# Two-layer modulated trunk: attention and linear-recurrent mixers between gated feed-forward blocks

A Trainium2 kernel in Tile, and a series of changes to it. Each change is traced through the code, then its result is given.

Each of two layers runs a feed-forward block, a mixer and a second feed-forward block over the residual `hT`; every block's input is normalised and modulated by columns of `modT`. Weights come from HBM through `nc.sync.dma_start` into the four `raw` slots of `rawp`, are split by `wsplit` into a high and a low part in the four `whi` and `wlo` slots, and are multiplied on TensorE into the PSUM pools `mm` and `aux`, four banks each. Many of the modulation columns are made in rounds: `mod_round_dve` accumulates 512 columns on VectorE into `acc`, and its `onehot` matmuls reduce them over the partitions. These rounds are generators that `fill` steps in between the blocks' own work, with `acc` in the pool that `hidp[0]` names when the round begins. Tile orders everything through tile slots and tracked reads and writes, and a pool opened after another has closed reuses its memory.

## The inputs

The reference program's inputs, by name, type and shape:

~~~text
x: float32 [1, 256, 1024]
c: float32 [1, 1024]
ctx: float32 [1, 256, 1024]
c_ctx: float32 [1024]
mod_w: float32 [2, 1024, 9216]
mod_b: float32 [2, 9216]
norm_g: float32 [2, 3, 1024]
ffn_w13: float32 [2, 2, 1024, 5632]
ffn_w2: float32 [2, 2, 2816, 1024]
ab_w_in: float32 [1, 1024, 1792]
ab_gate_norm_g: float32 [1, 512]
ab_spatial_w: float32 [1, 8, 128, 128]
ab_spatial_b: float32 [1, 8, 128]
ab_q_norm_g: float32 [1, 64]
ab_k_norm_g: float32 [1, 64]
ab_w_out: float32 [1, 1024, 1024]
ml_w_in: float32 [1, 1024, 3104]
ml_conv_w: float32 [1, 3, 1024]
ml_gate_b: float32 [1, 32]
ml_out_norm_g: float32 [1, 1024]
ml_w_out: float32 [1, 1024, 1024]
final_norm_g: float32 [1024]
~~~

## The kernel

This version passes the check below. Parts that the changes do not touch are left out, as marked.

~~~python
from contextlib import ExitStack
import concourse.bass as bass
import concourse.tile as tile
from concourse import mybir
from concourse.masks import make_identity
from concourse._compat import with_exitstack
F32 = mybir.dt.float32
F32R = mybir.dt.float32r
AF = mybir.ActivationFunctionType
ALU = mybir.AluOpType
AX = mybir.AxisListType
PSUM = bass.MemoryType.PSUM
P = 128
D = 1024
KD = D // P
T = 512
HT = 256
FH = 2816
KF = FH // P
EPS = 1e-6
HD = 64
LEAD = 60
GROUPED = 400
FILL = ((2.8, 1.2), (2.1, 1.2), (2.8, 1.2))
GROUPS = (((6, 10),), ((0, 4), (6, 10), (10, 12), (12, 16), (16, 18)))
LATROUND = (1, 10)
MIXDIRECT = {0: (10, 11), 3: (12, 13), 6: (14, 15), 9: (16, 17)}
SOFF = 2
FILLODD = range(9, 33)
NWH = 4
NSIL = 3
CHUNKS = ((0, 12), (12, 22))
CHUNKS = ((0, 12), (12, 22))
MAXG = 12
POKES = (1, 3)
RAWPOKES = (8, 16)
AHEAD = 2
OUT_STEPS = {6: 2, 7: 2, 8: 2}
# ... lines 39 to 66 left out
):
# ... lines 68 to 72 left out
    const = ctx.enter_context(tc.tile_pool(name="const", bufs=1))
    zp = ctx.enter_context(tc.tile_pool(name="zp", bufs=1))
    rawp = ctx.enter_context(tc.tile_pool(name="rawp", bufs=4))
    whp = ctx.enter_context(tc.tile_pool(name="whp", bufs=NWH))
    tmp = ctx.enter_context(tc.tile_pool(name="tmp", bufs=2))
    mm = ctx.enter_context(tc.tile_pool(name="mm", bufs=4, space=PSUM))
    aux = ctx.enter_context(tc.tile_pool(name="aux", bufs=4, space=PSUM))
    def bank(name="ps"):
        return mm.tile([P, 512], F32, tag="mm", name=name)
    def abank(name="pa"):
        return aux.tile([P, 512], F32, tag="aux", name=name)
    def wraw(src, k0, nk, c0, ncol, p=None):
        raw = (p or rawp).tile([P, 2048], F32, tag="raw", name="raw", bufs=7 if p else 4)
        v = raw[:, : nk * ncol].rearrange("p (k c) -> p k c", c=ncol)
        nc.sync.dma_start(
            out=v,
            in_=src[k0 * P : (k0 + nk) * P, c0 : c0 + ncol].rearrange("(k p) c -> p k c", p=P),
        )
        return v
    def wsplit(view, a, b):
        hi_t, lo_t = (whp.tile([P, 1024], F32R, tag=tg, name=tg) for tg in ("whi", "wlo"))
# ... lines 94 to 102 left out
    def tr(out_ps, in_sb, n=P):
        pe.transpose(out_ps, in_sb, ident[:n, :n])
# ... lines 105 to 108 left out
    ident = const.tile([P, P], F32, name="ident")
    make_identity(nc, ident)
    ones = const.tile([P, P], F32, name="ones")
    dve.memset(ones, 1.0)
    onehot = const.tile([P, MAXG + 31], F32, name="onehot")
    dve.memset(onehot, 0.0)
    dve.memset(onehot[:, MAXG - 1 : MAXG], 1.0)
    mhalf = const.tile([P, 16], F32, name="mhalf")
    dve.memset(mhalf, -0.5)
    xstack = ctx.enter_context(ExitStack())
    xin = xstack.enter_context(tc.tile_pool(name="xin", bufs=4))
    hT = const.tile([P, KD, T], F32, name="hT")
    def load_x(t):
        src = x[0] if t < 2 else cx[0]
        xt = xin.tile([P, D], F32, tag="xt", name="xt")
        nc.sync.dma_start(out=xt, in_=src[(t % 2) * P : (t % 2 + 1) * P, :])
        return xt
    def load_mod(k):
        raw = xin.tile([P, KD, 2, P], F32, tag="raw", name="mod0", bufs=7)
# ... lines 128 to 133 left out
    crow = xin.tile([16, P], F32, tag="crow", name="crow", bufs=1)
# ... lines 135 to 138 left out
    rows = xin.tile([84, P], F32, tag="rows", name="rows", bufs=1)
# ... lines 140 to 144 left out
    for l in range(2):
        br = xin.tile([72, P], F32, tag="brows", name="brows", bufs=2)
        nc.sync.dma_start(out=br, in_=mod_b[l].rearrange("(r p) -> r p", p=P))
        brs.append(br)
    stat = const.tile([P, 4], F32, name="stat")
    s_st = const.tile([P, KD, SOFF + 32], F32, name="s_st")
    dve.memset(s_st, 0.0)
    def token_tile(t):
        xt = xts[t]
        sq = xin.tile([P, D], F32, tag="raw", name="sq", bufs=7)
# ... lines 155 to 169 left out
    cols = const.tile([P, 84], F32, name="cols")
# ... lines 171 to 174 left out
    modb = const.tile([P, 2, 72], F32, name="modb")
# ... lines 176 to 182 left out
    modT = [const.tile([P, 72, 2], F32, name=f"modT{l}") for l in range(2)]
# ... lines 184 to 197 left out
    def mod_out(k, ps):
        sb = xin.tile([P, P], F32, tag="mod_sb", name="mod_sb", bufs=1)
# ... lines 200 to 202 left out
        part = tmp.tile([P, 2, 2], F32, tag="mod_part", name="mod_part")
# ... lines 204 to 206 left out
        dve.tensor_tensor(modT[0][:, k : 2 * KD : KD, :], pv[:, 1], part, op=ALU.add)
    filler = []
    group = {}
    current = [None]
    turn = [None]
    hidp = [None]
    until = [(1, 17)]
    def mod_round_dve(l, r, hp):
        nv = 1 if (l, r) >= LATROUND else 2
        acc = (
            hp.tile([P, 1024], F32, tag="a2", name="mod_acc", bufs=2)
            if until[0][1] < 18
            else hp.tile([P, 512], F32, tag="mod_acc", name="mod_acc", bufs=1)
        )[:, : nv * 512].rearrange("p (v c) -> p v c", v=nv)
        for kh in range(2):
            raw = wraw(mod_w[l], 4 * kh, 4, r * 512, 512)
            for k in range(4):
                for v in range(nv):
                    s1 = s_st[:, 4 * kh + k, SOFF + v : SOFF + v + 1]
                    if kh == 0 and k == 0:
                        dve.tensor_scalar(acc[:, v], raw[:, k], s1, None, op0=ALU.mult)
                    else:
                        dve.scalar_tensor_tensor(acc[:, v], raw[:, k], s1, acc[:, v], op0=ALU.mult, op1=ALU.add)
                    if nv == 2 and v == 1 or nv == 1 and k % 2 == 1:
                        yield
        r0, n = next((a, b - a) for a, b in GROUPS[l] if a <= r < b)
        m = r - r0
        if m == 0:
            group["ps"] = abank("mod_ps")
        ps = group["ps"]
        with tc.high_priority(offset=GROUPED):
            for j in range(4):
                pe.matmul(
                    ps[32 * j : 32 * (j + 1), : nv * P],
                    onehot[:, MAXG - 1 - m : MAXG + 31 - m],
                    acc[:, :, j * P : (j + 1) * P],
                    start=(m == 0),
                    stop=(m == n - 1),
                    tile_position=(0, 32 * j),
                )
        if m < n - 1:
            return
        sb = tmp.tile([P, T], F32, tag="sil", name="mod_sb2", bufs=NSIL)
        act.copy(sb[:, : nv * P], ps[:, : nv * P])
        pt = abank("modT_ps")
        o = slice(4 * r0, 4 * (r0 + n))
        for v in range(nv):
            tr(pt[:, v * P : (v + 1) * P], sb[:, v * P : (v + 1) * P])
        for v in range(nv):
            dve.tensor_tensor(
                modT[l][:, o, v].rearrange("p (i j) -> p i j", j=4),
                pt[:, v * P : (v + 1) * P].rearrange("p (j i) -> p i j", j=4)[:, :n],
                modb[:, l, o].rearrange("p (i j) -> p i j", j=4),
                op=ALU.add,
            )
    def mod_direct(l, rounds):
        n = len(rounds)
        ps = abank("mdir_ps")
        for m, r in enumerate(rounds):
            if m:
                yield
            raws = [wraw(mod_w[l], 4 * kh, 4, r * 512, 512) for kh in range(2)]
            for i in range(2):
                for j in range(4):
                    k = 2 * j + i
                    pe.matmul(
                        ps[32 * j : 32 * (j + 1), :],
                        s_st[:, k, SOFF - 2 * m : SOFF + 32 - 2 * m],
                        raws[k // 4][:, k % 4],
                        start=(m == 0 and i == 0),
                        stop=(m == n - 1 and i == 1),
                        tile_position=(0, 32 * j),
                    )
        yield
        sb = tmp.tile([P, T], F32, tag="sil", name="mdir_sb", bufs=NSIL)
        act.copy(sb, ps)
        pt = abank("mdirT_ps")
        for b in range(4):
            tr(pt[:, b * P : (b + 1) * P], sb[:, b * P : (b + 1) * P])
        red = tmp.tile([P, 4, 4], F32, tag="mod_red", name="mod_red", bufs=1)
        dve.tensor_reduce(
            red, pt.rearrange("p (b j c) -> p b c j", b=4, j=4)[:, :, :4], axis=AX.X, op=ALU.add
        )
        o = slice(4 * rounds[0], 4 * (rounds[0] + n))
        dve.tensor_tensor(
            modT[l][:, o].rearrange("p (m b) v -> p m b v", b=4),
            red.rearrange("p b (m v) -> p m b v", v=2),
            modb[:, l, o].rearrange("p (m b) -> p m b", b=4).unsqueeze(3).to_broadcast([P, n, 4, 2]),
            op=ALU.add,
        )
    def fill(n=1, more=True):
        for _ in range(n):
            while True:
                if current[0] is None:
                    if not filler or filler[0] > until[0]:
                        return
                    turn[0] = filler.pop(0)
                    current[0] = mod_round_dve(*turn[0], hidp[0])
                with tc.high_priority(offset=LEAD):
                    done = next(current[0], "end") == "end"
                if done:
                    current[0] = None
                    if n == 1 and not more:
                        return
                    continue
                break
    def mvec(l, v):
        end = next((b for a, b in GROUPS[l] if a <= 2 * v + 1 < b), 0) - 1
        if end < 0:
            return modT[l][:, v * 8 : (v + 1) * 8, :]
        while current[0] is not None or filler:
            nxt_round = turn[0] if current[0] is not None else filler[0]
            if nxt_round > (l, end):
                break
            fill(1)
        return modT[l][:, v * 8 : (v + 1) * 8, :]
    def new_z(n=T):
        return tuple(zp.tile([P, KD, T + 2], F32R, tag=tag, name=tag)[:, :, :n] for tag in ("zhi", "zlo"))
    def stats_from(acc, half):
        part, last = acc["sum"], acc["last"][half]
        st = abank("st_ps")
        for t in range(2):
            c0 = half * HT + t * P
            pe.matmul(st[:, t : t + 1], part[:, c0 : c0 + P], ones[:, 0:1], start=True, stop=False)
            pe.matmul(st[:, t : t + 1], last[:, t * P : (t + 1) * P], ones[:, 0:1], start=False, stop=True)
        return st[:, 0:2]
    pend = []
    def poke():
        if pend:
            pend.pop(0)()
    def settle():
        while pend:
            poke()
    def rstd(ssq):
        rs = tmp.tile([P, 2], F32, tag="rs", name="rs")
        rstd_of(rs, ssq, 1.0 / D)
        return rs
    def spread(rs):
        bc = abank("bc_ps")
        for t in range(2):
            dg = tmp.tile([P, P], F32, tag="diag", name="diag")
# ... lines 348 to 350 left out
    def norm_z(l, i, half, bc, A, ks, z):
        B = mvec(l, 3 * i)
        sl = slice(half * HT, (half + 1) * HT)
        for k in ks:
            t = tmp.tile([P, HT], F32, tag="nt", name="nt", bufs=3)
# ... lines 356 to 381 left out
    def new_A(l, i):
        A = tmp.tile([P, KD, 2], F32, tag="normA", name="normA")
        norm_A(A, l, i, slice(0, KD))
        return A
    def resid(acc, d, ps, c0, n, gate):
        for half in range(2):
            a, b = max(c0, half * HT), min(c0 + n, (half + 1) * HT)
            if a >= b:
                continue
            dve.scalar_tensor_tensor(
                hT[:, d, a:b],
                ps[:, a - c0 : b - c0],
                gate[:, d, half : half + 1],
                hT[:, d, a:b],
                op0=ALU.mult,
                op1=ALU.add,
            )
        if acc is None:
            return
        part = acc["sum"]
        if d == 0:
            act.activation(part[:, c0 : c0 + n], hT[:, d, c0 : c0 + n], AF.Square)
        elif d < KD - 1:
            sq = tmp.tile([P, T], F32, tag="sil", name="sq", bufs=NSIL)
            act.activation(sq[:, :n], hT[:, d, c0 : c0 + n], AF.Square)
            dve.tensor_tensor(part[:, c0 : c0 + n], part[:, c0 : c0 + n], sq[:, :n], op=ALU.add)
        else:
            sq = tmp.tile([P, HT], F32, tag="sil", name="sqlast", bufs=NSIL)
            act.activation(sq[:, :n], hT[:, d, c0 : c0 + n], AF.Square)
            acc["last"][c0 // HT] = sq
    def new_acc():
        return {"sum": tmp.tile([P, T], F32, tag="acc", name="acc", bufs=1), "last": {}}
    class Next:
        def __init__(self, l, i, halves=2):
            self.l, self.i, self.halves = l, i, halves
            self.z = None
# ... lines 418 to 421 left out
        def feature(self, d):
            if self.halves == 2:
                return
            if self.z is None:
                self.prep()
                B = mvec(self.l, 3 * self.i)[:, :, 0:1].to_broadcast([P, KD, 2])
# ... lines 428 to 431 left out
            t = tmp.tile([P, HT], F32, tag="nt", name="nt", bufs=3)
# ... lines 433 to 435 left out
        def half(self, acc, half):
            if half >= self.halves:
                return
            self.prep()
            got = {}
            def stats():
                got["rs"] = rstd(stats_from(acc, half))
            def scale():
                bc = spread(got["rs"])
                if self.halves == 1:
                    self.bc = hidp[0].tile([P, HT], F32, name="bcs")
                    act.copy(self.bc, bc[:, :HT])
                norm_z(self.l, self.i, half, bc, self.A, range(KD), self.z)
            pend.extend([stats, scale])
    class Final:
        def __init__(self):
            self.hg = None
            self.ps = {}
        def feature(self, d):
            if self.hg is None:
                self.hg = zp.tile([P, KD, T + 2], F32, tag="zhi", name="hg")
                self.ot = zp.tile([P, KD, T + 2], F32, tag="zlo", name="ot")
            dve.tensor_scalar(self.hg[:, d, :HT], hT[:, d, :HT], fing[:, d : d + 1], None, op0=ALU.mult)
        def turn(self, hf):
            for t in range(2):
# ... lines 461 to 463 left out
                self.ps[hf, t] = pt
        def finish(self, acc):
            rs = rstd(stats_from(acc, 0))
            self.turn(1)
            for hf in range(2):
                for t in range(2):
                    o = self.ot[:, hf * 2 + t, :512]
                    if t == 0:
                        act.activation(o, self.ps[hf, t], AF.Copy, scale=rs[:, t : t + 1])
                    else:
                        dve.tensor_scalar(o, self.ps[hf, t], rs[:, t : t + 1], None, op0=ALU.mult)
                    nc.sync.dma_start(out=out[0, t * P : (t + 1) * P, hf * 512 : (hf + 1) * 512], in_=o)
    def ffn(l, i, z, N, parts, nxt, fill13=0, fill2=0, first=None, raw=None, final=None):
        acc = new_acc()
        nf = [0.0]
        def tick(n):
            nf[0] += n
            while nf[0] >= 1.0:
                nf[0] -= 1.0
                fill(1)
        with tc.tile_pool(name=f"hid{l}{i}", bufs=1) as hp:
            hidp[0] = hp
            hh = hp.tile([P, KF, N], F32R, name="hh")
            hl = hp.tile([P, KF, N], F32R, name="hl")
            def hidden(f, pg, pu):
                sil = tmp.tile([P, T], F32, tag="sil", name="sil", bufs=NSIL)
# ... lines 490 to 493 left out
            def hidden_raw(f, pg, pu):
                col = hp.tile([P, 2], F32, tag="col", name="col", bufs=2)
                gu = hp.tile([P, 2, HT], F32, tag="gu", name="gu", bufs=2)
# ... lines 497 to 499 left out
                sil = tmp.tile([P, T], F32, tag="sil", name="sil", bufs=NSIL)
# ... lines 501 to 504 left out
            for cc in range(KF // 2):
# ... lines 506 to 547 left out
                else:
                    for j in range(2):
# ... lines 550 to 552 left out
                        for r in (rg, ru):
                            wh, wl = wsplit(r[:, :, j * P : (j + 1) * P], KD, P)
                            ps = abank("ps") if raw is not None and cc == 1 else bank()
                            for k in range(KD):
                                mm3(ps[:, :N], wh[:, k], wl[:, k], z[0][:, k, :N], z[1][:, k, :N], k == 0, k == KD - 1)
# ... lines 558 to 560 left out
            gate = tmp.tile([P, KD, 2], F32, tag="gate", name="gate")
            dve.tensor_scalar(gate[:, :, 0:1], mvec(l, 2 + 6 * i)[:, :, 0:1], 0.5, None, op0=ALU.mult)
            for dp in range(KD // 2):
                last = dp == KD // 2 - 1
                for half, (c0, c1) in enumerate([(0, HT), (HT, T)] if last and N == T else [(0, N)]):
                    pss = [bank() for _ in range(2)]
                    for k0, nk in ((0, 8), (8, 7), (15, 7)):
                        if final is not None and last and k0 == 15:
                            final.turn(0)
                        r = wraw(w2[l, i], k0, nk, dp * 256, 256)
                        for j in range(2):
                            wh, wl = wsplit(r[:, :, j * P : (j + 1) * P], nk, P)
                            for k in range(nk):
                                kk = k0 + k
                                if half == 1 and j == 0 and kk in (2, 6):
                                    poke()
# ... lines 577 to 579 left out
                                )
                        if not last:
                            tick(fill2)
                        elif half == 0 and k0 == 0:
                            while current[0] is not None or (until[0] == (0, 9) and filler and filler[0] <= until[0]):
                                fill(1, more=False)
                    for j in range(2):
                        resid(acc, dp * 2 + j, pss[j][:, c0:c1], c0, c1 - c0, gate)
                        if final is not None:
                            final.feature(dp * 2 + j)
                    if last and nxt is not None:
                        nxt.half(acc, half)
            if final is not None:
                final.finish(acc)
    def ffn512(l, i, z, nxt, rates, first=None, direct=None):
        acc = new_acc()
        nf = [0.0]
        W = w13[l, i]
        def tick(n):
            nf[0] += n
            while nf[0] >= 1.0:
                nf[0] -= 1.0
                fill(1)
        with tc.tile_pool(name=f"hid{l}{i}", bufs=1) as hp:
            hidp[0] = hp
            nh = max(b - a for a, b in CHUNKS)
            hh = hp.tile([P, nh, T], F32R, name="hh")
            hl = hp.tile([P, nh, T], F32R, name="hl")
            lat, ctx = slice(0, HT), slice(HT, T)
            lo4, hi4 = slice(0, 4), slice(4, 8)
            B = {"B11": (lo4, lat), "B21": (hi4, lat), "B22": (hi4, ctx), "T1": (lo4, ctx)}
            mov = {n: (z[0][:, ks, ts], z[1][:, ks, ts]) for n, (ks, ts) in B.items()}
            for n in ("T2", "T3", "T4"):
                mov[n] = tuple(hp.tile([P, 4, HT], F32R, name=f"{n}{p}") for p in "hl")
            zf = {}
            def split_to(dst, src):
                act.copy(dst[0], src)
                dve.tensor_tensor(dst[1], src, dst[0].bitcast(F32), op=ALU.subtract)
            def z_sum(t, n, ts):
                for m, ks in enumerate((lo4, hi4)):
                    dve.tensor_tensor(t[:, 4 * m : 4 * m + 4], z[0][:, ks, ts].bitcast(F32), z[1][:, ks, ts].bitcast(F32), op=ALU.add)
            def z_tile(name):
                zf[name] = rawp.tile([P, KD, HT], F32, tag="raw", name=name, bufs=4)
                return zf[name]
# ... lines 624 to 641 left out
            def src(cc, u, kh):
                c0 = (1 - u) * FH + cc * 256
                return W[kh * 512 : (kh + 1) * 512, c0 : c0 + 256].rearrange("(k p) c -> p k c", p=P)
            def half_tile(t, n):
                return t[:, n * 1024 : (n + 1) * 1024].rearrange("p (k c) -> p k c", c=256)
            class Pair:
                def __init__(self, cc):
                    self.cc = cc
                    self.w = {}
                    r = rawp.tile([P, 2048], F32, tag="raw", name="rsum", bufs=4)
# ... lines 652 to 658 left out
                def plain(self):
                    r = rawp.tile([P, 2048], F32, tag="raw", name="rpl", bufs=4)
                    t = hp.tile([P, 1024], F32, tag="a2", name="ra2", bufs=2)
                    self.raw["a1"], self.raw["g2"], self.raw["a2"] = half_tile(r, 0), half_tile(r, 1), half_tile(t, 0)
                    for n, at in (("a1", (0, 0)), ("g2", (1, 1)), ("a2", (0, 1))):
                        nc.sync.dma_start(out=self.raw[n], in_=src(self.cc, *at))
                def split(self, n):
                    raw = self.raw
                    if n == "S2":
                        dve.tensor_tensor(raw["a1"], raw["S3"], raw["g2"], op=ALU.add)
                    if n == "S4":
                        dve.tensor_tensor(raw["a1"], raw["a1"], raw["a2"], op=ALU.add)
                    self.w[n] = wsplit(raw["a1" if n in ("S2", "S4") else n], 4, 256)
# ... lines 672 to 691 left out
            def sil_tile(name):
                return hp.tile([P, T], F32, tag="sl", name=name, bufs=4)
# ... lines 694 to 701 left out
            def pair_products(pr, nx, f, early):
                b, w, s1 = pr.b, pr.w, pr.s1
                a, c = bank("pa"), abank("pc")
                def plain_up():
                    product(a, w["a2"], "B21", True)
# ... lines 707 to 735 left out
                sl = tmp.tile([P, T], F32, tag="sil", name="sl", bufs=NSIL)
# ... lines 737 to 765 left out
            def load_cc(cc):
                return wraw(W, 0, KD, cc * 256, 256), wraw(W, 0, KD, FH + cc * 256, 256)
# ... lines 768 to 781 left out
            else:
# ... lines 783 to 789 left out
                for n, ts in enumerate((lat, ctx)):
# ... lines 791 to 798 left out
                    for a, k in order:
                        if a == 0 and k in POKES:
                            poke()
                        mm3(pss[a][:, ts], ws[a][0][:, k], ws[a][1][:, k], z[0][:, k, ts], z[1][:, k, ts], k == 0, k == KD - 1)
                for n in ("a1", "a2", "S2", "S4"):
                    pr.split(n)
                split_to(mov["T1"], zf["zlat"][:, 0:4])
# ... lines 806 to 808 left out
            gate = tmp.tile([P, KD, 2], F32, tag="gate", name="gate")
            for ch, (f0, f1) in enumerate(CHUNKS):
                open_pair(pr)
                while cc * 2 < f1:
                    nx = Pair(cc + 1) if (cc + 1) * 2 < f1 else None
                    pair_products(pr, nx, cc * 2 - f0, ahead.pop())
                    ahead.append(False)
                    pr = nx
                    cc += 1
                nk = f1 - f0
                blocks = [(k, min(4, nk - k)) for k in range(0, nk, 4)]
                late, spare = [], []
                for dp in range(KD // 2):
                    if dp == 0 and ch == 0 and direct is not None:
                        rounds = mod_direct(l, direct)
                        next(rounds)
                    if dp == 3 and ch == 0:
                        pr = Pair(cc)
                    last = ch == len(CHUNKS) - 1 and dp == KD // 2 - 1
                    def load_block(k0, n):
                        if not spare:
                            t = rawp.tile([P, 2048], F32, tag="raw", name="raw2", bufs=4)
                            spare.extend([half_tile(t, 1), half_tile(t, 0)])
                        v = spare.pop()[:, :n]
                        nc.sync.dma_start(
                            out=v,
                            in_=w2[l, i][(f0 + k0) * P : (f0 + k0 + n) * P, dp * 256 : (dp + 1) * 256].rearrange(
                                "(k p) c -> p k c", p=P
                            ),
                        )
                        return wsplit(v, n, 256)
                    pss = [bank() for _ in range(2)]
                    kept = {}
                    for half, ts in enumerate((lat, ctx) if last else (slice(0, T),)):
                        for k0, n in blocks:
                            if k0 not in kept:
                                kept[k0] = load_block(k0, n)
                            wh, wl = kept[k0]
                            for j in range(2):
                                cs = slice(j * P, (j + 1) * P)
                                for k in range(n):
                                    kk = k0 + k
                                    if half == 1 and j == 0 and kk in (2, 6):
                                        poke()
# ... lines 853 to 856 left out
                            if ch == 0 and dp == 0 and k0 == 4 and direct is not None:
                                next(rounds)
                            if ch == 0 and dp == 1 and k0 == 0:
                                if direct is not None:
                                    next(rounds, None)
                                dve.tensor_scalar(gate, mvec(l, 2 + 6 * i), 0.5, None, op0=ALU.mult)
                                late.pop(0)()
                            if not last and (dp or ch or direct is None):
                                tick(rates[ch] * n / 4)
                            elif half == 0 and k0 == 0:
                                while current[0] is not None or (until[0] == (0, 9) and filler and filler[0] <= until[0]):
                                    fill(1, more=False)
                        def finish(dp=dp, pss=pss, ts=ts, ch=ch):
                            for j in range(2):
                                resid(acc if ch else None, dp * 2 + j, pss[j][:, ts], ts.start, ts.stop - ts.start, gate)
                        if ch == 0 and dp == 0:
                            late.append(finish)
                        else:
                            finish()
                        if last:
                            nxt.half(acc, half)
                if ch == 0:
                    while current[0] is not None:
                        fill(1, more=False)
                    pr.plain()
                    for n in ("a1", "a2", "S2"):
                        pr.split(n)
    def fm_weights(src, c0):
        r = wraw(src, 0, KD, c0, 256)
        return [wsplit(r[:, :, j * P : (j + 1) * P], KD, P) for j in range(2)]
    def fm_body(ws, z, N, consume, between=None):
        for j in range(2):
            wh, wl = ws[j]
            ps = bank()
            for k in range(KD):
                mm3(ps[:, :N], wh[:, k], wl[:, k], z[0][:, k, :N], z[1][:, k, :N], k == 0, k == KD - 1)
                if k == 3 and N == T:
                    yield
                if k == 3 and between is not None:
                    between()
            consume(j, ps[:, :N])
            yield
    def tm_weights(src, c0):
        r = wraw(src, 0, KD, c0, 256)
        return [wsplit(r[:, 4 * s : 4 * s + 4, :], 4, 256) for s in range(2)]
    def tm_tile(ws, t, z, consume, between=None):
# ... lines 903 to 905 left out
        for k in range(KD):
            wh, wl = ws[k // 4]
            if between is not None and k == 4:
                between()
            zh, zl = z[0][:, k, sl], z[1][:, k, sl]
            pe.matmul(o, zh, wh[:, k % 4], start=(k == 0), stop=False)
            pe.matmul(o, zh, wl[:, k % 4], start=False, stop=False)
            pe.matmul(o, zl, wh[:, k % 4], start=False, stop=(k == KD - 1))
# ... lines 914 to 918 left out
    def stream(chunks):
        ws = chunks[0][0]()
        for n, (_, body) in enumerate(chunks):
# ... lines 922 to 924 left out
            yield from body(here)
    def out_proj(load, korder, zh, zl, N, gate, nxt):
        acc = new_acc()
        for q in range(2):
# ... lines 929 to 960 left out
    def even_mixer(l, z, em, nxt):
        W = ab_w_in[0]
        rt = em.tile([P, 2, 2, HD], F32, name="rt")
        nc.sync.dma_start(out=rt, in_=rope_t.rearrange("(t p) a d -> p t a d", p=P))
        gb = em.tile([P, 2, HD], F32, name="gb")
        nc.sync.dma_start(out=gb[:, 0, :], in_=q_g[0].partition_broadcast(P))
        nc.sync.dma_start(out=gb[:, 1, :], in_=k_g[0].partition_broadcast(P))
        tabC = em.tile([P, 2, 2, HD], F32, name="tabC")
        tabS = em.tile([P, 2, 2, HD], F32, name="tabS")
# ... lines 970 to 977 left out
        kst = em.tile([P, 2, 2, T], F32R, name="kst")
        qst = {}
        lo64, hi64 = slice(0, 64), slice(64, 128)
        va = em.tile([P, 4, P], F32, name="va")
        cath = em.tile([P, KD, T], F32R, name="cath")
        catl = em.tile([P, KD, T], F32R, name="catl")
        qs = [em.tile([P, 512], F32, tag="qs", name=f"qs{t}", bufs=4) for t in range(4)]
        rsq = em.tile([P, 4, 8], F32, name="rsq")
        def ssq_rstd(ps, nh, dst, scale):
            n = nh * HD
            sq = em.tile([P, 256], F32, tag="qsq", name="qsq", bufs=2)
# ... lines 989 to 993 left out
        def rope_g(t, ps, nh, which, dst):
# ... lines 995 to 999 left out
            s3 = tmp.tile([P, HT], F32, tag="nt", name="qs3", bufs=3)
# ... lines 1001 to 1013 left out
            def f(t, ps):
                rope_g(t, ps, 4, 0, qs[t].rearrange("p (i w d) -> p i w d", w=2, d=HD)[:, :, w])
                ssq_rstd(ps, 4, rsq[:, t, 4 * w : 4 * w + 4], 0.125)
            return f
        def q_transpose(t):
            qst[t] = em.tile([P, 4, 2, P], F32R, tag="qst", name="qst", bufs=2)
# ... lines 1020 to 1035 left out
        def use_kv(t, ps):
            act.copy(va[:, t], ps[:, P : 2 * P])
            ks = em.tile([P, 2 * P], F32, tag="ks", name="ks", bufs=3)
            kt = tmp.tile([P, HT], F32, tag="nt", name="kt", bufs=3)[:, :P]
            rs = em.tile([P, 8], F32, tag="qrs", name="krs", bufs=3)
# ... lines 1041 to 1071 left out
        bbc = em.tile([P, 4, P], F32, name="bbc")
# ... lines 1073 to 1077 left out
        wsT = em.tile([P, 8, P], F32, name="wsT")
        for g2 in range(2):
            wr = tmp.tile([P, T], F32, tag="sil", name="wr", bufs=NSIL).rearrange("p (g s) -> p g s", g=4)
# ... lines 1081 to 1085 left out
        vn = [em.tile([P, 512], F32, tag="qs", name=f"vn{t}", bufs=4) for t in range(4)]
        us = {}
        def gelu2(dst, ps, n):
            w = tmp.tile([P, T], F32, tag="sil", name="gl", bufs=NSIL)[:, :n]
# ... lines 1090 to 1094 left out
        def use_v(cv):
            def f(t, ps):
                vt = em.tile([P, 256], F32, tag="vt", name="vt", bufs=2)
                gelu2(vt, ps, 256)
                sq = em.tile([P, 256], F32, tag="qsq", name="vsq", bufs=2)
                act.activation(sq, vt, AF.Square)
                rs = em.tile([P, 8], F32, tag="qrs", name="vrs", bufs=3)
# ... lines 1102 to 1111 left out
        def gate_pair(i):
# ... lines 1113 to 1123 left out
            at = tmp.tile([P, T], F32, tag="sil", name="at", bufs=NSIL)
# ... lines 1125 to 1135 left out
        def v_part(cv):
            return (lambda: tm_weights(W, 512 + cv * 256)) if cv else (lambda: wv0), lambda ws: tm_body(ws, z, use_v(cv))
        def u_part(cv):
            us[cv] = em.tile([P, 2, T], F32, tag="u", name="u", bufs=1)
            def use_u(j, ps):
                gelu2(us[cv][:, j], ps, T)
                gate_pair(2 * cv + j)
            return (lambda: fm_weights(W, cv * 256)), lambda ws: fm_body(ws, z, T, use_u)
        def gmlp():
            return stream([v_part(0), u_part(0), v_part(1), u_part(1)])
        units = [(t, p) for t in range(4) for p in range(4)]
        st = {}
        def keys(t):
            return (0, 4) if t < 2 else (2, 2)
        def att_score(n):
            t, p = units[n]
            key0, nkt = keys(t)
            nk = nkt * P
            scs = []
            for w in range(2):
                sc = abank("sc_ps")
                for part in range(2):
                    pe.matmul(
                        sc[:, :nk],
                        qst[t][:, p, w],
                        kst[:, w, part, key0 * P : key0 * P + nk],
                        start=(part == 0),
                        stop=(part == 1),
                    )
                scs.append(sc)
            mx = em.tile([P, 2], F32, tag="mx", name="mx", bufs=3)
            sm = em.tile([P, 2], F32, tag="sm", name="sm", bufs=3)
            prs = []
            for w in range(2):
                dve.tensor_reduce(mx[:, w : w + 1], scs[w][:, :nk], axis=AX.X, op=ALU.max)
                rq = rsq[:, t, 4 * w + p : 4 * w + p + 1]
                dve.scalar_tensor_tensor(mx[:, w : w + 1], mx[:, w : w + 1], -1.0, rq, op0=ALU.mult, op1=ALU.mult)
                pr = em.tile([P, 512], F32, tag="pr", name="pr", bufs=4)
                act.activation(
                    pr[:, :nk], scs[w][:, :nk], AF.Exp, bias=mx[:, w : w + 1], scale=rq, accum_out=sm[:, w : w + 1]
                )
                prs.append(pr)
            dve.reciprocal(sm, sm)
            for w in range(2):
                (dve, pool)[w].tensor_scalar(prs[w][:, :nk], prs[w][:, :nk], sm[:, w : w + 1], None, op0=ALU.mult)
            st[n] = prs
        def att_transpose(n):
# ... lines 1183 to 1185 left out
            for w in range(2):
# ... lines 1187 to 1189 left out
                pT = em.tile([P, 512], F32, tag="pT", name="pT", bufs=3)
# ... lines 1191 to 1212 left out
        g = gmlp()
        next(g, None)
        k_transpose(2)
        next(g, None)
        k_transpose(3)
        att_score(0)
        next(g, None)
        att_score(1)
        def wout(dp):
            raw = rawp.tile([P, 2048], F32, tag="raw", name="raw")
            v = raw.rearrange("p (k c) -> p k c", c=256)
            cs = slice(dp * 256, (dp + 1) * 256)
            nc.sync.dma_start(out=v[:, 0:4], in_=ab_w_out[0, 0:512, cs].rearrange("(k p) c -> p k c", p=P))
            for w in range(2):
# ... lines 1227 to 1231 left out
        og_ = rounds = None
        for n in range(16):
            if n in MIXDIRECT:
                rounds = mod_direct(0, MIXDIRECT[n])
            if rounds is not None:
                next(rounds, None)
            if n + 2 < 16:
                att_score(n + 2)
            if next(g, "end") == "end":
                if og_ is None:
                    og_ = out_proj(wout, [0, 1, 4, 5, 6, 7, 2, 3], cath, catl, T, mvec(l, 5), nxt)
                next(og_)
            att_transpose(n)
            if n > 0:
                att_value(n - 1)
        att_value(15)
        for _ in og_:
            pass
    def odd_mixer(l, z, om, nxt):
        W = ml_w_in[0]
        hidp[0] = om
        until[0] = (1, 18)
        VW = ML_V + 2
        def conv_silu(j, ps, N, dst):
            y = om.tile([P, T], F32, tag="gt", name="cy", bufs=7)
            act.activation(y[:, :N], ps, AF.Copy, scale=convw[:, 1, j : j + 1])
            y3 = y[:, :N].rearrange("p (s t) -> p s t", t=HT)
            p3 = ps.rearrange("p (s t) -> p s t", t=HT)
            dve.scalar_tensor_tensor(
                y3[:, :, 1:HT], p3[:, :, 0 : HT - 1], convw[:, 0, j : j + 1], y3[:, :, 1:HT], op0=ALU.mult, op1=ALU.add
            )
            dve.scalar_tensor_tensor(
                y3[:, :, 0 : HT - 1], p3[:, :, 1:HT], convw[:, 2, j : j + 1], y3[:, :, 0 : HT - 1], op0=ALU.mult, op1=ALU.add
            )
            act.activation(dst, y[:, :N], AF.Silu)
        qT = om.tile([P, 4, HT], F32, name="qT")
# ... lines 1268 to 1273 left out
        gw = rawp.tile([P, 2048], F32, tag="raw", name="gw")
        gwv = gw[:, :1024].rearrange("p (k c) -> p k c", c=P)
        pool.memset(gwv, 0.0)
        gbias = om.tile([P, 1], F32, name="gbias")
# ... lines 1278 to 1290 left out
        G = om.tile([P, T], F32, tag="gt", name="G", bufs=7)
        act.activation(G, gps, AF.Identity, bias=gbias)
        selp = om.tile([P, 2, 8, 64], F32R, name="selp")
        selh = om.tile([P, 64], F32R, name="selh")
# ... lines 1295 to 1300 left out
        mask = om.tile([P, 2, P], F32, name="mask")
# ... lines 1302 to 1305 left out
        ab = om.tile([P, T], F32, tag="gt", name="ab", bufs=7)
        dve.scalar_tensor_tensor(ab[fr], G[fr], -1.0, G[fr], op0=ALU.mult, op1=ALU.max)
        act.activation(ab[fr], ab[fr], AF.Exp, scale=-1.0)
        uu = om.tile([P, T], F32, tag="gt", name="uu", bufs=7)
        dve.tensor_scalar(uu[fr], ab[fr], 1.0, None, op0=ALU.add)
        ln = om.tile([P, T], F32, tag="gt", name="ln", bufs=7)
# ... lines 1312 to 1315 left out
        LI = om.tile([64, T], F32, tag="gt", name="LI", bufs=7)
        LF = om.tile([64, T], F32, tag="gt", name="LF", bufs=7)
# ... lines 1318 to 1329 left out
        bcum = om.tile([64, T], F32, tag="gt", name="bcum", bufs=7)
# ... lines 1331 to 1335 left out
        M = om.tile([64, T], F32, tag="gt", name="M", bufs=7)
        mst = om.tile([64, 4], F32, name="mst")
# ... lines 1338 to 1346 left out
        NM = om.tile([64, T], F32, tag="gt", name="NM", bufs=7)
        dve.tensor_scalar(NM, M, -1.0, None, op0=ALU.mult)
        aN = om.tile([64, 2], F32, name="aN")
        ep = om.tile([64, T], F32, tag="gt", name="ep", bufs=7)
        aj = om.tile([64, HT], F32, name="aj")
# ... lines 1352 to 1359 left out
        fl = om.tile([64, HT], F32, name="fl")
        dve.tensor_tensor(fl, NM[:, HT:T], bcum[:, HT:T], op=ALU.subtract)
        act.activation(fl, fl, AF.Exp)
        pk = om.tile([P, T], F32, tag="gt", name="pk", bufs=7)
# ... lines 1364 to 1367 left out
        pkl = om.tile([64, 3, HT], F32, name="pkl")
# ... lines 1369 to 1371 left out
        nms = om.tile([P, 2, HT], F32R, name="nms")
        act.copy(nms[0:64], pkl[:, 1:3])
        dve.tensor_tensor(nms[64:128], pkl[:, 1:3], nms[0:64].bitcast(F32), op=ALU.subtract)
        def sel(d, p):
            return selp[:, d, 2 * p : 2 * p + 2, :].rearrange("r h c -> r (h c)")
        tokc = om.tile([P, 4, P], F32, name="tokc")
        tokf = om.tile([P, 2, 64], F32, name="tokf")
        adec = om.tile([P, 8, 2], F32, name="adec")
        ogT = om.tile([P, 8], F32, name="ogT")
        og = tmp.tile([8, P], F32, tag="rows", name="og", bufs=1)
# ... lines 1382 to 1398 left out
        kT = om.tile([P, 4, T], F32, name="kT")
# ... lines 1400 to 1404 left out
        def v_part(p):
            def body(ws):
                vs[p] = om.tile([P, 4, 2, VW], F32, tag="v", name="v", bufs=2)
# ... lines 1408 to 1412 left out
        def o_part(p):
            def body(ws):
                sgs[p] = om.tile([P, 2, HT], F32, tag="sg", name="sg", bufs=4)
# ... lines 1416 to 1420 left out
        def kvo():
            return stream([k_part(0), k_part(1), v_part(0)] + [o_part(p) for p in range(4)] + [v_part(p) for p in range(1, 4)])
        seq = ((2, 3, 0), (3, 2, 1))
        Cs, qas = {}, {}
        def states(p):
# ... lines 1426 to 1428 left out
            ek = om.tile([P, 6, P], F32, tag="ek", name="ek", bufs=2)
# ... lines 1430 to 1439 left out
            C = om.tile([P, 2, 2, VW], F32, tag="Cst", name="Cst", bufs=2)
# ... lines 1441 to 1463 left out
            qas[p] = om.tile([P, 2, HT], F32, tag="qa", name="qa", bufs=2)
# ... lines 1465 to 1472 left out
        rh = om.tile([P, 8, HT], F32R, name="rh")
        rl = om.tile([P, 8, HT], F32R, name="rl")
        wts, hss = {}, {}
        def weights(h):
# ... lines 1477 to 1491 left out
            wt = om.tile([P, 512], F32, tag="gt", name="wt", bufs=7)
# ... lines 1493 to 1504 left out
        def combine(h):
            p, w = h // 2, h % 2
            hp = slice(64 * w, 64 * w + 64)
            hs = om.tile([P, 2, ML_V], F32, tag="hs", name="hs", bufs=3)
            ss = om.tile([P, 2], F32, tag="ss", name="ss", bufs=3)
            for t in range(2):
# ... lines 1511 to 1520 left out
                dn = om.tile([P, 2], F32, tag="dn", name="dn", bufs=4)
# ... lines 1522 to 1527 left out
                sq = om.tile([P, ML_V], F32, tag="osq", name="osq", bufs=1)
# ... lines 1529 to 1533 left out
        def readout(h):
            pt = abank("hT_ps")
            for t in range(2):
                tr(pt[:, t * P : (t + 1) * P], hss[h][:, t])
            rr = om.tile([P, HT], F32, tag="gt", name="rr", bufs=7)
            dve.tensor_tensor(rr, pt[:, :HT], sgs[h // 2][:, h % 2], op=ALU.mult)
            act.copy(rh[:, h], rr)
            dve.tensor_tensor(rl[:, h], rr, rh[:, h].bitcast(F32), op=ALU.subtract)
        g = kvo()
        ran = [0]
        def run(n):
            for _ in range(n):
                next(g, None)
                ran[0] += 1
                if ran[0] in FILLODD:
                    fill(1)
        run(8)
        run(4)
# ... lines 1552 to 1555 left out
        run(4)
        og_ = out_proj(lambda dp: wraw(ml_w_out[0], 0, KD, dp * 256, 256), list(range(KD)), rh, rl, HT, mvec(l, 5), nxt)
        for h in range(8):
            if h < 7 and h % 2 == 0:
# ... lines 1560 to 1567 left out
            for _ in range(OUT_STEPS.get(h, 0)):
                next(og_)
            if h > 0:
                readout(h - 1)
        for _ in range(OUT_STEPS[8]):
            next(og_)
        readout(7)
        for _ in og_:
            pass
    bcs = [xin.tile([P, HT], F32, tag="bc", name="bc", bufs=2) for _ in range(2)]
    def scale_of(half):
        act.copy(bcs[half], spread(rstd(stat[:, 2 * half : 2 * half + 2]))[:, :HT])
    z = new_z()
    A = tmp.tile([P, KD, 2], F32, tag="normA", name="normA")
# ... lines 1582 to 1592 left out
    wraws = [rawp.tile([P, 2048], F32, tag="raw", name="raw0", bufs=4).rearrange("p (k c) -> p k c", c=256) for _ in wcol]
    first = [bank() for _ in range(4)] + [abank() for _ in range(2)]
    wsp = []
    for a in range(6):
        wp, nb = (whp, NWH) if a < 4 else (xin, 2)
        wsp.append(
            [
                wp.tile([P, 1024], F32R, tag=tg, name=tg, bufs=nb).rearrange("p (k c) -> p k c", c=P)
# ... lines 1601 to 1608 left out
    def step(a, k):
        mm3(first[a], wsp[a][0][:, k], wsp[a][1][:, k], z[0][:, k], z[1][:, k], k == 0, k == KD - 1)
# ... lines 1611 to 1638 left out
    HALVES = [(0, HT), (HT, T)]
    filler.extend([(0, r) for r in range(6, 10)] + [(1, r) for r in range(18) if r not in (4, 5)])
    nxt = Next(0, 1)
    until[0] = (0, 9)
    ffn512(0, 0, z, nxt, FILL[0], first=first, direct=(4, 5))
    z = nxt.z
    nxt = Next(0, 2)
    with tc.tile_pool(name="em", bufs=1) as em:
        even_mixer(0, z, em, nxt)
    z = nxt.z
    nxt = Next(1, 0)
    until[0] = (1, 17)
    ffn512(0, 1, z, nxt, FILL[1])
    z = nxt.z
    nxt = Next(1, 1)
    until[0] = (1, 17)
    ffn512(1, 0, z, nxt, FILL[2], direct=(4, 5))
    z = nxt.z
    nxt = Next(1, 2, 1)
    with tc.tile_pool(name="om", bufs=1) as om:
        odd_mixer(1, z, om, nxt)
    ffn(1, 1, nxt.z, HT, [(0, HT)], None, raw=nxt, final=Final())
ML_V = 128
# ... lines 1662 to 1672 left out
_INS = [
# ... lines 1674 to 1677 left out
_OUTS = [((1, 256, 1024), "float32")]
def kernel(**inputs):
# ... lines 1680 to 1688 left out
    for name, a in vals.items():
        arrays[f"in_{name}_dram"] = a
        args.append(nc.dram_tensor(f"in_{name}_dram", a.shape, _mybir.dt.from_np(a.dtype), kind="ExternalInput").ap())
    for i, (shape, dtype) in enumerate(_OUTS):
        dt = _mybir.dt.from_np(_np.dtype(dtype))
        args.append(nc.dram_tensor(f"out_{i}_dram", shape, dt, kind="ExternalOutput").ap())
# ... lines 1695 to 1699 left out
~~~

## The check

Each version is built for the chip and then run in the instruction-level simulator with its race detector on. The run must end, and the outputs must be finite and agree with the reference within bounds. A version can fail by a data race (a PSUM bank conflict among them), a semaphore race, a deadlock, NaN or inf, wrong values, a read of memory that it has not written, or a refusal by the build. The simulator fills memory that was never written with NaN and refuses most reads of bytes that still belong to an earlier tile. Tile gives a tile its slot at its first write; tiles of one tag take their slots in the order in which the code first writes them, while other ready work may be reordered; a deadlock over slots is found when the kernel is built.

## Change 1, to the kernel above

~~~diff
--- before.py
+++ after.py
@@ -229,6 +229,7 @@
                         dve.scalar_tensor_tensor(acc[:, v], raw[:, k], s1, acc[:, v], op0=ALU.mult, op1=ALU.add)
                     if nv == 2 and v == 1 or nv == 1 and k % 2 == 1:
                         yield
+        yield
         r0, n = next((a, b - a) for a, b in GROUPS[l] if a <= r < b)
         m = r - r0
         if m == 0:
@@ -318,7 +319,7 @@
             nxt_round = turn[0] if current[0] is not None else filler[0]
             if nxt_round > (l, end):
                 break
-            fill(1)
+            fill(1, more=False)
         return modT[l][:, v * 8 : (v + 1) * 8, :]
     def new_z(n=T):
         return tuple(zp.tile([P, KD, T + 2], F32R, tag=tag, name=tag)[:, :, :n] for tag in ("zhi", "zlo"))
@@ -1572,6 +1573,8 @@
         for _ in range(OUT_STEPS[8]):
             next(og_)
         readout(7)
+        while current[0] is not None:
+            fill(1, more=False)
         for _ in og_:
             pass
     bcs = [xin.tile([P, HT], F32, tag="bc", name="bc", bufs=2) for _ in range(2)]
~~~

The change adds a `yield` before a round's `onehot` matmuls, makes `mvec` call `fill(1, more=False)`, and drains `current[0]` after `readout(7)`. Two things are to be checked: whether no round begun in `om` is still suspended when that pool closes, and whether any round left for `mvec(l, 2 + 6 * i)` inside `ffn` finds room for `mod_acc` and free `raw` and `aux` slots there.

A round now takes nine steps for `nv` 2 and five for `nv` 1; the `ffn512` calls finish everything up to (1, 9). In `om` there are 24 `FILLODD` fills, and `mvec(1, 5)` adds three or fewer, against 30 steps for (1, 10) to (1, 15). So the round open at `readout(7)` is not past (1, 15), and the new loop ends it without starting another. In the rest of `og_`, `mvec(1, 7)` ends (1, 15); `more=False` returns there, and `filler[0]` = (1, 16) breaks the loop. `om` closes with `current[0]` None.

In `ffn`, `hidp[0]` is `hid11`, and `mvec(1, 8)` runs (1, 16) and (1, 17) to their ends before `gate` is read. Each `mod_acc` is 512 × 4 = 2,048 bytes, beside `hh` and `hl` of 22,528 each, less than the 88 KiB pool of `ffn512`. The second `acc` follows the first one's matmuls. The rounds' `raw` tiles follow all `w13` loads and have VectorE readers that need no later tile. `mod_ps` and `modT_ps` take two of four `aux` banks.

Verdict: it passes the check.

Result: the version passed the check.

## Change 2, to the kernel above

~~~diff
--- before.py
+++ after.py
@@ -21,12 +21,12 @@
 HD = 64
 LEAD = 60
 GROUPED = 400
-FILL = ((2.8, 1.2), (2.1, 1.2), (2.8, 1.2))
-GROUPS = (((6, 10),), ((0, 4), (6, 10), (10, 12), (12, 16), (16, 18)))
+FILL = ((2.6, 2.2), (2.6, 2.2), (2.6, 2.2))
+GROUPS = (((6, 12), (16, 18)), ((0, 4), (6, 10), (10, 12), (12, 16), (16, 18)))
 LATROUND = (1, 10)
-MIXDIRECT = {0: (10, 11), 3: (12, 13), 6: (14, 15), 9: (16, 17)}
+MIXDIRECT = {4: (12, 13), 8: (14, 15)}
 SOFF = 2
-FILLODD = range(9, 33)
+FILLODD = range(13, 25)
 NWH = 4
 NSIL = 3
 CHUNKS = ((0, 12), (12, 22))
~~~

The change sets new values for `FILL`, `GROUPS[0]`, `MIXDIRECT` and `FILLODD`, and leaves `filler` and `until` as they are. Two things are to be checked: whether every round that `GROUPS[0]` lists is run to its group's end so that its `modT[0]` columns are written before they are read, and whether every round begun in `om` under the new `FILLODD` finishes before that pool closes.

`GROUPS[0]` now begins with (6, 12), so `n` is 6 and only `m` = 5 gets past `if m < n - 1:` to the add into `modT[0]`. `filler` still lists (0, 6) to (0, 9) for layer 0. Round (0, 9) has `m` = 3 and returns after its matmuls; (0, 10) and (0, 11) are in neither `filler` nor `MIXDIRECT`.

At the end of the first `ffn512`, `nxt.half` leads to `norm_z`, whose `mvec(0, 3)` computes `end` = 11. Its loop meets `filler[0]` = (1, 0), which is greater than (0, 11), breaks, and returns columns 24 to 31 of `modT[0]`, which no instruction has written. A chip would use stale bytes. Rounds 16 and 17 are missing too, but columns 64 to 71 are first read in the next `ffn512`.

The second place holds. The new rates drain through (1, 15) before `om`; (1, 16) and (1, 17) then need nine fills, and `range(13, 25)` gives twelve. The normalisation reads unwritten memory.

Verdict: it reads memory that it has not written, or goes out of bounds.

Result: the version read memory that it had not written, or went out of bounds.

~~~text
RuntimeError: Attempt to read data for sbuf tensor modT0_123 (id: 25) accessed memory that's uninitialized
~~~

## Change 3, to the kernel above

~~~diff
--- before.py
+++ after.py
@@ -876,8 +876,6 @@
                         if last:
                             nxt.half(acc, half)
                 if ch == 0:
-                    while current[0] is not None:
-                        fill(1, more=False)
                     pr.plain()
                     for n in ("a1", "a2", "S2"):
                         pr.split(n)
~~~

The change removes the loop that finishes the current round at the end of the first chunk of `ffn512`, before `pr.plain()`. Two things are to be checked: whether the `a2` and `raw` slots held by a suspended round leave enough for `Pair.plain` and the second chunk's pairs, and whether the altered progress through `filler` still lets every round begun in `om` finish before that pool closes.

In the first call the drain loop at `dp` 0 of chunk 0 already ends (0, 6) to (0, 9), and no round crosses the boundary. In the other two, chunk 0 makes 25 fills, 12 × 2.1 or 9 × 2.8, so three rounds of eight steps end and the next stands at its first step: (1, 3) or (1, 10). It holds one of two `a2` slots and one `raw` tile. The remaining readers of that tile are VectorE operations on `acc` and `s_st`; they need no slot, so the tile comes free. `ra2` is read only by its own pair's `split`, for "a2" and "S4", so the one remaining `a2` slot passes from pair to pair. No pair waits for the round, whose next load stands behind theirs.

In chunk 1, nine fills end the suspended round, and the drain at `last` ends whatever is then open: (0, 9), (1, 6) and (1, 12) are the last rounds of the three calls. `mvec(1, 0)` finds (1, 3) done, and `mvec(1, 3)` finds (1, 9) done. Five rounds of four steps remain for `om`: 20 steps and a closing call, 21 of the 24 fills that `FILLODD` gives over the steps of `kvo`. None outlives the pool.

Verdict: it passes the check.

Result: the version passed the check.

## Change 4, on top of change 3

~~~diff
--- before.py
+++ after.py
@@ -21,12 +21,12 @@
 HD = 64
 LEAD = 60
 GROUPED = 400
-FILL = ((2.8, 1.2), (2.1, 1.2), (2.8, 1.2))
-GROUPS = (((6, 10),), ((0, 4), (6, 10), (10, 12), (12, 16), (16, 18)))
+FILL = ((2.6, 2.2), (2.6, 2.2), (2.6, 2.2))
+GROUPS = (((6, 12), (16, 18)), ((0, 4), (6, 10), (10, 12), (12, 16), (16, 18)))
 LATROUND = (1, 10)
-MIXDIRECT = {0: (10, 11), 3: (12, 13), 6: (14, 15), 9: (16, 17)}
+MIXDIRECT = {4: (12, 13), 8: (14, 15)}
 SOFF = 2
-FILLODD = range(9, 33)
+FILLODD = range(13, 25)
 NWH = 4
 NSIL = 3
 CHUNKS = ((0, 12), (12, 22))
@@ -263,8 +263,6 @@
         n = len(rounds)
         ps = abank("mdir_ps")
         for m, r in enumerate(rounds):
-            if m:
-                yield
             raws = [wraw(mod_w[l], 4 * kh, 4, r * 512, 512) for kh in range(2)]
             for i in range(2):
                 for j in range(4):
@@ -277,7 +275,6 @@
                         stop=(m == n - 1 and i == 1),
                         tile_position=(0, 32 * j),
                     )
-        yield
         sb = tmp.tile([P, T], F32, tag="sil", name="mdir_sb", bufs=NSIL)
         act.copy(sb, ps)
         pt = abank("mdirT_ps")
@@ -581,7 +578,7 @@
                         if not last:
                             tick(fill2)
                         elif half == 0 and k0 == 0:
-                            while current[0] is not None or (until[0] == (0, 9) and filler and filler[0] <= until[0]):
+                            while current[0] is not None or (until[0] == (0, 11) and filler and filler[0] <= until[0]):
                                 fill(1, more=False)
                     for j in range(2):
                         resid(acc, dp * 2 + j, pss[j][:, c0:c1], c0, c1 - c0, gate)
@@ -817,19 +814,19 @@
                     cc += 1
                 nk = f1 - f0
                 blocks = [(k, min(4, nk - k)) for k in range(0, nk, 4)]
-                late, spare = [], []
+                late = []
                 for dp in range(KD // 2):
-                    if dp == 0 and ch == 0 and direct is not None:
-                        rounds = mod_direct(l, direct)
-                        next(rounds)
+                    if dp == 1 and ch == 0:
+                        if direct is not None:
+                            mod_direct(l, direct)
+                        dve.tensor_scalar(gate, mvec(l, 2 + 6 * i), 0.5, None, op0=ALU.mult)
+                        late.pop(0)()
                     if dp == 3 and ch == 0:
                         pr = Pair(cc)
                     last = ch == len(CHUNKS) - 1 and dp == KD // 2 - 1
                     def load_block(k0, n):
-                        if not spare:
-                            t = rawp.tile([P, 2048], F32, tag="raw", name="raw2", bufs=4)
-                            spare.extend([half_tile(t, 1), half_tile(t, 0)])
-                        v = spare.pop()[:, :n]
+                        r = rawp.tile([P, 2048], F32, tag="raw", name="raw2", bufs=4)[:, : n * 256]
+                        v = r.rearrange("p (k c) -> p k c", c=256)
                         nc.sync.dma_start(
                             out=v,
                             in_=w2[l, i][(f0 + k0) * P : (f0 + k0 + n) * P, dp * 256 : (dp + 1) * 256].rearrange(
@@ -854,17 +851,10 @@
                                         pss[j][:, ts], wh[:, k, cs], wl[:, k, cs],
                                         hh[:, kk, ts], hl[:, kk, ts], kk == 0, kk == nk - 1,
                                     )
-                            if ch == 0 and dp == 0 and k0 == 4 and direct is not None:
-                                next(rounds)
-                            if ch == 0 and dp == 1 and k0 == 0:
-                                if direct is not None:
-                                    next(rounds, None)
-                                dve.tensor_scalar(gate, mvec(l, 2 + 6 * i), 0.5, None, op0=ALU.mult)
-                                late.pop(0)()
-                            if not last and (dp or ch or direct is None):
+                            if not last:
                                 tick(rates[ch] * n / 4)
                             elif half == 0 and k0 == 0:
-                                while current[0] is not None or (until[0] == (0, 9) and filler and filler[0] <= until[0]):
+                                while current[0] is not None or (until[0] == (0, 11) and filler and filler[0] <= until[0]):
                                     fill(1, more=False)
                         def finish(dp=dp, pss=pss, ts=ts, ch=ch):
                             for j in range(2):
@@ -1227,12 +1217,10 @@
                     in_=ab_w_out[0, 512 + 256 * w : 768 + 256 * w, cs].rearrange("(k p) c -> p k c", p=64),
                 )
             return v
-        og_ = rounds = None
+        og_ = None
         for n in range(16):
             if n in MIXDIRECT:
-                rounds = mod_direct(0, MIXDIRECT[n])
-            if rounds is not None:
-                next(rounds, None)
+                mod_direct(0, MIXDIRECT[n])
             if n + 2 < 16:
                 att_score(n + 2)
             if next(g, "end") == "end":
@@ -1248,7 +1236,6 @@
     def odd_mixer(l, z, om, nxt):
         W = ml_w_in[0]
         hidp[0] = om
-        until[0] = (1, 18)
         VW = ML_V + 2
         def conv_silu(j, ps, N, dst):
             y = om.tile([P, T], F32, tag="gt", name="cy", bufs=7)
@@ -1635,9 +1622,9 @@
     first = (first, wraws[2:])
     xstack.close()
     HALVES = [(0, HT), (HT, T)]
-    filler.extend([(0, r) for r in range(6, 10)] + [(1, r) for r in range(18) if r not in (4, 5)])
+    filler.extend([(0, r) for r in range(6, 12)] + [(0, 16), (0, 17)] + [(1, r) for r in range(18) if r not in (4, 5)])
     nxt = Next(0, 1)
-    until[0] = (0, 9)
+    until[0] = (0, 11)
     ffn512(0, 0, z, nxt, FILL[0], first=first, direct=(4, 5))
     z = nxt.z
     nxt = Next(0, 2)
~~~

The change retunes the fill schedule and groups, makes `mod_direct` a plain function, gives each `load_block` its own `raw` tile, and drops the `until` value `(1, 18)`. Two things are to be checked: whether a round suspended across the chunk boundary leaves `a2` and `raw` slots enough for the second chunk's pairs, and whether every round finishes in its own pool before `mvec`'s callers read its `modT` columns.

Chunk 0 now makes 31 fills (12 × 2.6) and chunk 1 makes 16. (0, 9) crosses the boundary after seven of eight steps, (1, 3) after one, (1, 13) after three. Each holds one `a2` slot and a `raw` tile whose remaining VectorE readers need no slot. The other `a2` slot serves the pairs in turn, since `ra2` is read only by its pair's own `split`. Each `raw2` tile has one reader, its `wsplit`, which waits on no round.

`mod_direct` has no `yield`, so each call writes its rounds' columns at once: rounds 4 and 5 before the `mvec` at `dp == 1`, rounds 12 to 15 at `n` = 4 and 8. In `hid00`, 47 fills reach the seventh step of (0, 11), and the drain under `until` (0, 11) completes group (6, 12). In `hid01`, `mvec(0, 8)` ends (0, 16) and (0, 17), and the fills and drain reach (1, 7). In `hid10` they reach (1, 17). `filler` is empty when `om` opens, so nothing there needs (1, 18).

Verdict: it passes the check.

Result: the version passed the check.

## Change 5, to the kernel above

~~~diff
--- before.py
+++ after.py
@@ -229,6 +229,7 @@
                         dve.scalar_tensor_tensor(acc[:, v], raw[:, k], s1, acc[:, v], op0=ALU.mult, op1=ALU.add)
                     if nv == 2 and v == 1 or nv == 1 and k % 2 == 1:
                         yield
+        yield
         r0, n = next((a, b - a) for a, b in GROUPS[l] if a <= r < b)
         m = r - r0
         if m == 0:
@@ -828,7 +829,7 @@
                     def load_block(k0, n):
                         if not spare:
                             t = rawp.tile([P, 2048], F32, tag="raw", name="raw2", bufs=4)
-                            spare.extend([half_tile(t, 1), half_tile(t, 0)])
+                            spare.extend([half_tile(t, 0)])
                         v = spare.pop()[:, :n]
                         nc.sync.dma_start(
                             out=v,
~~~

The change adds a `yield` before a round's `onehot` matmuls and makes `load_block` put one block, not two, in each `raw` tile. Two things are to be checked: whether every round begun with `hidp[0]` set to `om` issues its matmuls before that pool closes, and whether the four `raw` slots of `rawp` serve the additional `raw2` tiles beside `rsum`, `mod_direct` and the rounds without a circular wait.

The fills count steps, not tiles: nine per round for `nv` 2, five for `nv` 1 after the new `yield`. With 25 and 9 fills per call, `ffn512` ends at (1, 9), and eight rounds remain at `om`, 40 steps against 24 `FILLODD` fills. `mvec(1, 7)` then calls `fill(1)` until past (1, 15); the call that ends (1, 15) also begins (1, 16), whose `acc` is a tile of `om`. Nothing steps it again there.

The circle closes in `ffn`. `hid11` reuses the memory of `om`, so writes to `hh` need that `acc` released. Its remaining `raw` load is traced in `mvec(l, 2 + 6 * i)`, behind the `w13` loads. Those need splits, and splits need one of four `whi` slots, held for matmuls that wait behind writes to tiles of `hid11`. All four `raw` slots fill ahead of the round's load.

The `raw2` tiles hold: 24 per `ffn512` where there were 12, each read by its own `wsplit` alone. The wait in `ffn` is circular without them.

Verdict: it deadlocks.

Result: the version deadlocked.

~~~text
DeadlockException: Deadlock detected!
Tile whi_16251 (needed by I-16253, InstTensorCopy from kernel.py::96) is waiting for a slot of tag 'whi' (without tag= or offset=, a tile's tag is its name) of pool 'whp' (bufs=4); all of that tag's slots are held by whi_16121, whi_16150, whi_16184, whi_16213.
Tile raw_16507 (needed by I-16508, InstDMACopy from kernel.py::87) is waiting for a slot of tag 'raw' (without tag= or offset=, a tile's tag is its name) of pool 'rawp' (bufs=4); all of that tag's slots are held by raw_16247, raw_16249, raw_16377, raw_16379.
If the tiles on a line above must be live at the same time, raise bufs= for their tag or give some of them another tag.
  line 1696, in kernel: with _tile.TileContext(nc) as tc:
~~~

## Change 6, on top of change 4

~~~diff
--- before.py
+++ after.py
@@ -213,11 +213,7 @@
     until = [(1, 17)]
     def mod_round_dve(l, r, hp):
         nv = 1 if (l, r) >= LATROUND else 2
-        acc = (
-            hp.tile([P, 1024], F32, tag="a2", name="mod_acc", bufs=2)
-            if until[0][1] < 18
-            else hp.tile([P, 512], F32, tag="mod_acc", name="mod_acc", bufs=1)
-        )[:, : nv * 512].rearrange("p (v c) -> p v c", v=nv)
+        acc = hp.tile([P, nv, 512], F32, tag="mod_acc", name="mod_acc", bufs=1)
         for kh in range(2):
             raw = wraw(mod_w[l], 4 * kh, 4, r * 512, 512)
             for k in range(4):
~~~

The change allocates a round's `acc` always under the tag `mod_acc` with one buffer, where it took an `a2` slot of two. Two things are to be checked: whether a round suspended across the chunk boundary, holding `mod_acc` and a `raw` slot, leaves the pairs the `raw` slots they need, and whether the pool of `ffn512` fits in SBUF with `mod_acc` beside the two `a2` buffers.

`acc` now takes `mod_acc`, so both `a2` slots belong to `ra2`. Chunk 0 still makes 31 fills, and (0, 9), (1, 3) or (1, 13) crosses the boundary with `mod_acc` and one `raw` tile. The remaining readers of that tile are VectorE operations on `acc` and `s_st`, which need no slot, so it is freed without the pairs. The round's later tiles stand behind `rsum` and `rpl` in tag order, and no pair reads what a round writes. With one buffer, the next round's `acc` follows the `onehot` matmuls of the one before, which are traced first.

The pool of `ffn512` holds `hh` and `hl` (2 × 24,576 bytes), six T tiles of 4,096, two `a2` of 4,096 and four `sl` of 2,048: 90,112. One `mod_acc` of 2 × 512 × 4 = 4,096 makes 94,208. In the kernel above, `om` opens at the same place, and its printed tiles take 94,836 bytes including `mod_acc`, so the new sum fits. `filler` is empty before `om`, which gains no tile.

Verdict: it passes the check.

Result: the version passed the check.

## Change 7, to the kernel above

~~~diff
--- before.py
+++ after.py
@@ -828,7 +828,7 @@
                     def load_block(k0, n):
                         if not spare:
                             t = rawp.tile([P, 2048], F32, tag="raw", name="raw2", bufs=4)
-                            spare.extend([half_tile(t, 1), half_tile(t, 0)])
+                            spare.extend([half_tile(t, 0)])
                         v = spare.pop()[:, :n]
                         nc.sync.dma_start(
                             out=v,
~~~

The change makes `load_block` use only the first half of each `raw2` tile, so that every block takes a `raw` slot of its own. Two things are to be checked: whether the four `raw` slots serve these tiles beside `rsum`, the `mod_direct` loads and the rounds' loads without a circular wait, and whether each slot is reused only after `wsplit` has read the block in it.

`spare` now receives one half, so every `load_block` call finds it empty and takes a `raw` tile: three blocks for each of four `dp`, 12 per chunk. The only reader of such a tile is the `wsplit` in the same call; its `whi` slot is freed by matmuls into `pss`. `mod_direct` reads its two `raw` tiles per round with matmuls into `mdir_ps`, and the rounds read theirs on VectorE with `acc` and `s_st`. Apart from the two tiles that `mod_direct` reads together, none of these readers needs a `raw` tile that comes later. From `dp == 3` on, `rsum` keeps one slot until its pair's `split`; the other three turn over, so each load gets its turn.

`half_tile(t, 0)` is columns 0 to 1023, and `[:, :n]` is both what the DMA writes and what `wsplit(v, n, 256)` reads; the other half is never read. A tile's release depends on all its accessors, so the next tile in that slot waits for the split. For `last`, `kept` stores the split tiles, three of four `whi` slots, and not the `raw` view.

Verdict: it passes the check.

Result: the version passed the check.

## Change 8, to the kernel above

~~~diff
--- before.py
+++ after.py
@@ -1229,12 +1229,10 @@
                     in_=ab_w_out[0, 512 + 256 * w : 768 + 256 * w, cs].rearrange("(k p) c -> p k c", p=64),
                 )
             return v
-        og_ = rounds = None
+        og_ = None
         for n in range(16):
             if n in MIXDIRECT:
-                rounds = mod_direct(0, MIXDIRECT[n])
-            if rounds is not None:
-                next(rounds, None)
+                mod_direct(0, MIXDIRECT[n])
             if n + 2 < 16:
                 att_score(n + 2)
             if next(g, "end") == "end":
~~~

The change replaces the stepping of `rounds` in the attention loop of `even_mixer` by a bare call of `mod_direct(0, MIXDIRECT[n])`. Two things are to be checked: whether that call alone issues the loads, the matmuls and the write to `modT[0]` in the body of `mod_direct`, and whether the `modT[0]` columns of rounds 10 to 17 are written before the users of `mvec(l, 5)` and later vectors read them.

The body of `mod_direct` contains `yield` statements, so a call returns a generator and runs no line of it. The body runs only under `next`, and the loop now drops the object. At `n` = 0, 3, 6 and 9 no `abank`, no `wraw`, no matmul and no `dve.tensor_tensor` into `modT[l][:, o]` is issued.

Rounds 10 to 17 own columns 40 to 71 of `modT[0]`. The other printed writers reach columns 0 to 15 (`modT[0][:, k : 2 * KD : KD, :]`), 16 to 23 (`direct=(4, 5)`) and 24 to 39 (the group (6, 10)). `mvec(0, 5)` tests 2 × 5 + 1 = 11 against that single group, gets `end` = -1 and returns columns 40 to 47 at once. `out_proj` receives them as its gate, and `resid` uses `gate[:, d, half : half + 1]` as the scalar that multiplies the product. Those bytes were never written; on a chip they would be stale values. Columns 48 to 71 are also missing, for `Next(0, 2)` and the next `gate`, but are read later.

Verdict: it reads memory that it has not written, or goes out of bounds.

Result: the version read memory that it had not written, or went out of bounds.

~~~text
RuntimeError: Attempt to read data for sbuf tensor modT0_123 (id: 25) accessed memory that's uninitialized
~~~
